# A change to a kernel

A Trainium2 kernel in Tile for eight cores. Each change is traced through the code before it is run; then its result is given, and at the end why.

## The inputs

From the reference program:

~~~python
D_MODEL = 1024
BATCH = 1
SEQ = 256
DEPTH = 1
N_META = 16
S5_GROUP = 16
S5_GROUPS = 32
S5_WIDTH = S5_GROUP * S5_GROUPS
S5_STATE = 64
DT_MIN = 0.001
DT_MAX = 0.1
HG_HEADS = 4
HG_HEAD_DIM = 128
HG_WIDTH = HG_HEADS * HG_HEAD_DIM
CHUNK = 64
N_BRANCH = 2
IN_WIDTH = S5_WIDTH + 4 * HG_WIDTH + N_BRANCH * D_MODEL
IN_SPLITS = (S5_WIDTH, S5_WIDTH + HG_WIDTH, S5_WIDTH + 2 * HG_WIDTH,
             S5_WIDTH + 3 * HG_WIDTH, S5_WIDTH + 4 * HG_WIDTH)
N_EXPERTS = 32
TOP_K = 4
D_EXPERT = D_MODEL
SWIGLU_ALPHA = 1.702
SWIGLU_LIMIT = 7.0
MOE_BLOCK = 256
EPS = 1e-6
kernel_name = "hybrid_s5_hgrn2_moe_meta"
~~~

The reference program's inputs, by name, type and shape, before any split over the cores:

~~~text
x: bfloat16 [1, 256, 1024]
meta_tokens: bfloat16 [16, 1024]
norm1_gain: bfloat16 [1, 1024]
w_in: bfloat16 [1, 1024, 4608]
s5_lambda_re: bfloat16 [1, 32, 64]
s5_lambda_im: bfloat16 [1, 32, 64]
s5_log_dt: bfloat16 [1, 32]
s5_b_re: bfloat16 [1, 32, 64, 16]
s5_b_im: bfloat16 [1, 32, 64, 16]
s5_c_re: bfloat16 [1, 32, 16, 64]
s5_c_im: bfloat16 [1, 32, 16, 64]
s5_d: bfloat16 [1, 32, 16]
s5_w_glu: bfloat16 [1, 512, 512]
hgrn_lb_logits: bfloat16 [2, 512]
hgrn_norm_gain: bfloat16 [1, 512]
w_branch_s5: bfloat16 [1, 512, 1024]
w_branch_hgrn: bfloat16 [1, 512, 1024]
w_out: bfloat16 [1, 1024, 1024]
norm2_gain: bfloat16 [1, 1024]
w_router: bfloat16 [1, 1024, 32]
b_router: bfloat16 [1, 32]
w_gate_up: bfloat16 [1, 32, 1024, 2048]
b_gate_up: bfloat16 [1, 32, 2048]
w_down: bfloat16 [1, 32, 1024, 1024]
b_down: bfloat16 [1, 32, 1024]
final_norm_gain: bfloat16 [1024]
~~~

## The kernel

This version passes the check below. Parts that the changes do not touch are left out, as marked.

~~~python
import contextlib
import math
import numpy as np
import concourse.bass as bass
from concourse.libnrt import PhysicalAddress, get_dma_mask_from_physical, logical_to_physical_core_id
from concourse import mybir
ALL = ("core_a", "core_b", "hbm")
F32 = mybir.dt.float32
BF16 = mybir.dt.bfloat16
I32 = mybir.dt.int32
U8 = mybir.dt.uint8
AF = mybir.ActivationFunctionType
OP = mybir.AluOpType
AX = mybir.AxisListType
CAP = 64
REST = 256 - CAP
RING1 = 11
RING2 = 4
T = 272
MAGIC = 12582912.0
TWO_PI = 6.2831845
SEGS = ((64, 0), (32, 512), (32, 768))
NSEG = len(SEGS)
GATHER = dict(repeat="R (q s) f -> S (R q) s f", sizes={"s": 8})
# ... lines 25 to 45 left out
def _tables():
# ... lines 47 to 56 left out
    f32 = np.concatenate(cols, 1)
    return f32, off
def kernel(tc, ins, outs):
    nc = tc.nc
# ... lines 61 to 63 left out
    V, S, G, PE, SP = nc.vector, nc.scalar, nc.gpsimd, nc.tensor, nc.sync
    def act(out, in_, func, **kw):
        return S.activation(out, in_, func, **kw)
    def tt(out, a, b, op, eng=None):
        return (eng or V).tensor_tensor(out=out, in0=a, in1=b, op=op)
    def ts(out, a, s1, s2, op0, op1=None, eng=None):
        if op1 is None:
            return (eng or V).tensor_scalar(out=out, in0=a, scalar1=s1, scalar2=None, op0=op0)
        return (eng or V).tensor_scalar(out=out, in0=a, scalar1=s1, scalar2=s2, op0=op0, op1=op1)
    def stt(out, a, s, b, op0, op1, **kw):
        return V.scalar_tensor_tensor(out=out, in0=a, scalar=s, in1=b, op0=op0, op1=op1, **kw)
    es = contextlib.ExitStack()
    with es:
# ... lines 77 to 79 left out
        def ct(shape, dt, name):
            return cp.tile(shape, dt, name=name)
        def ps(shape, name, dt=F32):
            return pp.tile(shape, dt, name=name, tag="ps")
        y1all = ct([64, 8, 256], BF16, "y1all")
        p2all = ct([128, 8, 256], BF16, "p2all")
        mall = ct([128, 8, 256], BF16, "mall")
        h1all = ct([128, 8, 256], BF16, "h1all")
        lgall = ct([128, 8, 66], F32, "lgall")
        rsall = [ct([128, 8, 2 * w], BF16, f"rsall{q}") for q, (w, _) in enumerate(SEGS)]
        h2all = [ct([128, 8 + 2 * (q == NSEG - 1), w + 2], F32, f"h2all{q}") for q, (w, _) in enumerate(SEGS)]
        vx = ct([128, 3, 128], BF16, "vx")
        exch = [vx, y1all, p2all, mall, h1all, *rsall, *h2all, lgall]
        es.enter_context(tc.manual_schedule())
        cc = es.enter_context(
            tc.collective(
                replica_groups=[list(range(8))], shared_outs=[t[:] for t in exch], sems=6 + 2 * NSEG
            )
        )
        S.preload_act_table_set("exp_and_others")
# ... lines 100 to 104 left out
        xin = ins["x"][0].rearrange("(t p) c -> t p c", p=128)
        SP.dma_start(out=xr[:, 0], in_=xin[0])
        cf = ct([128, f32np.shape[1]], F32, "cf")
        SP.dma_start(out=xr[:, 1], in_=xin[1])
        wo = ct([128, 8, 128], BF16, "wo")
        SP.dma_start(out=wo[:], in_=ins["w_out"][0].rearrange("(p s) c -> p s c", s=8))
        gq = ct([20, 128], BF16, "gq")
        S.dma_start(out=gq[16:18], in_=ins["s5_lambda_re"][0].rearrange("(j g) p -> j (g p)", j=2))
        S.dma_start(out=gq[18:20], in_=ins["s5_lambda_im"][0].rearrange("(j g) p -> j (g p)", j=2))
        xm = ct([16, 1024], BF16, "xm")
        S.dma_start(out=xm[:], in_=ins["meta_tokens"][:, :])
        S.dma_start(out=gq[0:8], in_=ins["norm1_gain"][0].rearrange("(k p) -> k p", p=128))
        S.dma_start(out=gq[8:16], in_=ins["norm2_gain"][0].rearrange("(k p) -> k p", p=128))
        ldq = ct([2, 2], BF16, "ldq")
        G.dma_start(out=ldq[:], in_=ins["s5_log_dt"][0].rearrange("(j g) -> j g", j=2))
        wglu = ct([64, 8, 64], BF16, "wglu")
        G.dma_start(out=wglu[:], in_=ins["s5_w_glu"][0].rearrange("(p s) c -> p s c", s=8))
        G.dma_start(out=cf[:], in_=t_f32[:, :])
        pid = SP.partition_id()
        pidv = V.partition_id()
        hd = (pid // 2) * 128
        own = pid * 64
        oth = hd + 64 - (pid % 2) * 64
        def swap(dst, src, sem):
            for arm in tc.SwitchCoreId([mybir.EngineType.Pool], n=128):
                peer = PhysicalAddress.from_phys(logical_to_physical_core_id(arm.logical ^ 1))
                cc.remote_dma(
                    dst, src, remote_sem=cc.sems[sem], pid=peer.pnc, routing_id=peer.rid,
                    dma_engine_mask=get_dma_mask_from_physical(arm.pa.phys, peer.phys),
                )
            cc.wait_inc(cc.sems[sem], 16, acquire=[dst])
        def C(name):
            a, b = foff[name]
            return cf[:, a:b]
        esA = contextlib.ExitStack()
        sp = esA.enter_context(tc.sbuf_pool(name="work", bufs=1))
        def wt(shape, dt, name, tag=None):
            return sp.tile(shape, dt, name=name, tag=tag or name)
        wi = wt([128, 8, 768], BF16, "wi", tag="wi")
        win = ins["w_in"][0].rearrange("(k p) c -> p k c", p=128)
        segs = [
            (0, own, 64),
            (64, 2048 + own, 64),
            (256, 1024 + hd, 128),
            (128, 512 + hd, 128),
            (640, 1536 + oth, 64),
            (704, 1536 + own, 64),
            (384, 2560 + pid * 128, 128),
            (512, 3584 + pid * 128, 128),
        ]
        br = ct([128, 2, 16], BF16, "br")
        bi = ct([128, 2, 16], BF16, "bi")
        cr_ = ct([64, 64], BF16, "cr_")
        ci_ = ct([64, 64], BF16, "ci_")
        lbq = ct([2, 128], BF16, "lbq")
        for i, (c0, src, n) in enumerate(segs):
            SP.dma_start(out=wi[:, :, c0 : c0 + n], in_=win[:, :, bass.ds(src, n)])
            if i == 2:
                SP.dma_start(out=br[:], in_=ins["s5_b_re"][0].rearrange("(j g) p h -> (g p) j h", j=2))
                SP.dma_start(out=bi[:], in_=ins["s5_b_im"][0].rearrange("(j g) p h -> (g p) j h", j=2))
            if i == 4:
                SP.dma_start(out=cr_[:], in_=ins["s5_c_re"][0].rearrange("g h p -> (g h) p"))
                SP.dma_start(out=ci_[:], in_=ins["s5_c_im"][0].rearrange("g h p -> (g h) p"))
            if i == 2:
                SP.dma_start(out=lbq[:], in_=ins["hgrn_lb_logits"][:, bass.ds(hd, 128)])
        hown = ct([128, 2, 128], BF16, "hown")
        wb = ct([128, 8, 128], BF16, "wb")
        SP.dma_start(out=wb[0:64], in_=ins["w_branch_s5"][0].rearrange("(p s) c -> p s c", s=8))
        SP.dma_start(out=wb[64:128], in_=ins["w_branch_hgrn"][0].rearrange("(p s) c -> p s c", s=8))
        wr = ct([128, 32], BF16, "wr")
        g2o = ct([128, 1], BF16, "g2o")
# ... lines 176 to 181 left out
        def late_loads():
            G.dma_start(out=wr[:], in_=ins["w_router"][0])
            G.dma_start(out=row[:, 128:160], in_=ins["b_router"][0].rearrange("(o c) -> o c", o=1))
            G.dma_start(out=bgu[:], in_=ins["b_gate_up"][0].rearrange("e (j r) -> j e r", j=8))
            o = 0
            for w, c in SEGS:
                sl = bass.ds(pidg * w + c, w)
                G.dma_start(out=bdn[:, o : o + w], in_=ins["b_down"][0][:, sl])
                G.dma_start(out=row[:, o : o + w], in_=ins["final_norm_gain"][sl].rearrange("(o c) -> o c", o=1))
                o += w
        stream, slots = [], []
        def paced(dst, src):
            d = SP.dma_start(out=dst, in_=src)
            if len(stream) >= 4:
                tc.add_manual_dep(
                    d.ins,
                    stream[-4].ins.name,
                    mybir.DependencyInfo(mybir.DependencyClass.Sync, mybir.DependencyReason.DATA),
                    reason="pace",
                )
            stream.append(d)
        def load_slot(i, pool, tag):
            e, q = divmod(i, 6)
            w = pool.tile([128, 4096], BF16, name="w", tag=tag)
# ... lines 206 to 212 left out
            elif e < 3:
                v = w[:].rearrange("p (j c) -> p j c", j=4)
                for j in range(4):
                    r = 512 * (q - 4) + 128 * j
                    paced(v[:, j, :], ins["w_down"][0, e, r : r + 128, :])
            else:
                v = w[:].rearrange("p (j c) -> p j c", j=8)
                src = ins["w_down"][0, e].rearrange("(j p) c -> p j c", p=128)
                if q == 4:
                    pieces = [(a, a + 2, 0, 512) for a in range(0, 8, 2)]
                else:
                    pieces = [(0, 4, 0, 256), (4, 8, 0, 256), (0, 4, 256, 512), (4, 6, 256, 512), (6, 8, 256, 512)]
                for a, b, c, d in pieces:
                    paced(v[:, a:b, c:d], src[:, a:b, 512 * (q - 4) + c : 512 * (q - 4) + d])
            slots.append(v)
        for i in range(RING1):
            load_slot(i, wp, "w")
        identb = ct([128, 128], BF16, "identb")
        ones = ct([128, 128], BF16, "ones")
        eps = ct([128, 1], F32, "eps")
        rmask = ct([128, T], F32, "rmask")
        warm = ct([128, 512], BF16, "warm")
        V.memset(ones[:], 1.0)
        V.memset(warm[:], 0.0)
        V.memset(eps[:], 1e-6)
        quarter = ct([128, 1], F32, "quarter")
        V.memset(quarter[:], 0.25)
        V.memset(rmask[:], 1.0)
        V.memset(rmask[:, 0:1], 0.0)
        V.memset(rmask[:, 16:272].rearrange("p (c l) -> p c l", l=32)[:, :, 0:1], 0.0)
        ssq = ct([128, 3], F32, "ssq")
        V.memset(ssq[:], 1.0)
# ... lines 245 to 251 left out
        def warm_at(tile_, n):
            w = tile_[:].rearrange("p a b -> p (a b)")
            for _ in range(n):
                PE.matmul(w, ones[:], warm[:], start=True, stop=True)
        def warm_pe(n):
            w_ps = ps([128, 512], "w_ps")
            for _ in range(n):
                PE.matmul(w_ps[:], ones[:], warm[:], start=True, stop=True)
        warm_pe(5)
        ldb = ct([2, 2, 64], BF16, "ldb")
        V.tensor_copy(out=ldb[:], in_=ldq[:].unsqueeze(2).to_broadcast([2, 2, 64]))
        gt_ps = ps([128, 22], "gt_ps", BF16)
        PE.transpose(gt_ps[:, 0:20], gq[:], identb[0:20, 0:20])
        PE.transpose(gt_ps[:, 20:22], ldb[:].rearrange("p g c -> p (g c)"), identb[0:2, 0:2])
        g12 = ct([128, 22], F32, "g12")
        warm_pe(7)
        lr, li, ldt = g12[:, 16:18], g12[:, 18:20], g12[:, 20:22]
        junk = wt([128, 1024], BF16, "junk", tag="x2b")
        junk2 = wt([128, 1024], BF16, "junk2", tag="x2a")
        s_ = {}
        def sm(name, n=2):
            s_[name] = wt([128, n], F32, "s5_" + name)
            return s_[name][:]
        dt, x_, th, e_, tx = sm("dt"), sm("x"), sm("th"), sm("e"), sm("tx")
        tu, nn, tri, trs = sm("tu"), sm("nn"), sm("tri", 6), sm("trs", 6)
# ... lines 277 to 279 left out
        act(junk[:], xr[:, 0], AF.Square, accum_out=ssq[:, 0:1])
        S.copy(out=g12[:], in_=gt_ps[:])
        act(dt, ldt, AF.Exp)
        act(junk[0:16], xm[:], AF.Square, accum_out=ssq[0:16, 2:3])
        stt(junk2[:], xr[:, 1], 1.0, xr[:, 1], OP.mult, OP.mult, accum_out=ssq[:, 1:2])
        m_, m2, rec, lrr, lii = sm("m"), sm("m2"), sm("rec"), sm("lrr"), sm("lii")
        lam_ops = [
# ... lines 287 to 310 left out
        act(tx, x_, AF.Tanh, scale=0.5)
        act(trs, tri, AF.Sin, scale=TWO_PI)
# ... lines 313 to 325 left out
        ts(em1, e_, 1.0, None, OP.add, eng=G)
        tt(em1, em1, tx, OP.mult, eng=G)
        rr = sm("rr")
        ts(rr, em1, 1.0, None, OP.add, eng=G)
        nr = sm("nr")
        tt(nr, em1, cosw, OP.mult, eng=G)
        sh2 = sm("sh2")
        tt(sh2, shw, shw, OP.mult, eng=G)
        ts(sh2, sh2, -2.0, None, OP.mult, eng=G)
        tt(nr, sh2, nr, OP.add, eng=G)
        ni = sm("ni")
        tt(ni, rr, sinw, OP.mult, eng=G)
        a1, a2, cre, cim = sm("a1"), sm("a2"), sm("cre"), sm("cim")
        a3, a4 = sm("a3"), sm("a4")
        tt(a1, nr, lrr, OP.mult, eng=G)
        tt(a2, ni, lii, OP.mult, eng=G)
        tt(a3, ni, lrr, OP.mult, eng=G)
        tt(a4, nr, lii, OP.mult, eng=G)
        tt(cre, a1, a2, OP.add, eng=G)
        tt(cim, a3, a4, OP.subtract, eng=G)
# ... lines 346 to 349 left out
        def b16(a):
            return a.unsqueeze(2).to_broadcast([128, 2, 16])
# ... lines 352 to 359 left out
        for j in range(2):
            for c, src in enumerate((bbr, bbi)):
                tt(
                    bd[:, j, c, :].rearrange("p (g h) -> p g h", g=4),
                    src[:, j, :].unsqueeze(1).to_broadcast([128, 4, 16]),
                    bm[:, j, :].unsqueeze(2).to_broadcast([128, 4, 16]),
                    OP.mult,
                    eng=G,
                )
        dsk = ct([64, 1], BF16, "dsk")
        G.dma_start(out=dsk[:], in_=ins["s5_d"][0].rearrange("g (h o) -> (g h) o", o=1))
        hgain = ct([128, 1], BF16, "hgain")
        G.dma_start(out=hgain[64:128, :], in_=ins["hgrn_norm_gain"][0].rearrange("(c o) -> c o", o=1))
        cx = wt([64, 2, 4, 64], BF16, "cx")
        for c, src in enumerate((cr_, ci_)):
            tt(
                cx[:, c],
                src[:].unsqueeze(1).to_broadcast([64, 4, 64]),
                C("cmaskC")[0:64].unsqueeze(2).to_broadcast([64, 4, 64]),
                OP.mult,
                eng=G,
            )
        asb = wt([128, 2, 128], BF16, "asb")
        G.memset(asb[:], 0.0)
        xg = wt([128, 8, T], BF16, "xg")
        tps = [ps([128, 2, T], "tp", BF16) for _ in range(4)]
        for i, (n, lo) in enumerate(((128, 16), (128, 144), (16, 0))):
            for k in range(8):
                src = xn[:, i, 128 * k : 128 * k + 128] if n == 128 else xnm[:, 128 * k : 128 * k + 128]
                PE.transpose(tps[k // 2][:, k % 2, lo : lo + n], src, identb[0:n, 0:n])
        for k in range(4):
            act(xg[:, k], tps[k // 2][:, k % 2], AF.Copy, scale=g12[:, k : k + 1])
        for k in (4, 6):
            tt(
                xg[:, k : k + 2], tps[k // 2][:],
                g12[:, k : k + 2].unsqueeze(2).to_broadcast([128, 2, T]), OP.mult,
            )
        ts(pn[:], ph[:], MAGIC, MAGIC, OP.add, OP.subtract)
        tt(ph[:], ph[:], pn[:], OP.subtract)
        def proj(c0, m, lo, name, p=None, ks=range(8)):
            p = p if p is not None else ps([m, T - lo], name)[:]
            for k in ks:
                PE.matmul(p, wi[:, k, c0 : c0 + m], xg[:, k, lo:T], start=(k == 0), stop=(k == 7))
            return p
        uo = proj(0, 128, 0, "uo")
        uT = wt([64, T], BF16, "uT")
        S.copy(out=uT[:], in_=uo[0:64, :])
        tab = wt([128, 4, T], F32, "tab")
        act(tab[:], ph[:], AF.Sin, scale=TWO_PI)
        S.preload_act_table_set("exp_and_others")
        tabb = wt([128, 4, 256], BF16, "tabb")
        lbt = ct([128, 5], F32, "lbt")
        bt_ps = ps([64, 4, 128], "bt_ps", BF16)
        for j in range(2):
            for c in range(2):
                PE.transpose(bt_ps[:, 2 * j + c, :], bd[:, j, c, :], identb[:])
        bt = wt([64, 4, 128], BF16, "bt")
        V.tensor_copy(out=bt[:], in_=bt_ps[:])
        f_ps = proj(256, 128, 0, "f_ps", ks=range(2))
        bu = []
        for i in range(4):
            b = ps([128, T], "bu")
            PE.matmul(b[:], bt[:, i, :], uT[:], start=True, stop=True)
            bu.append(b)
        lb_ps = ps([128, 1], "lb_ps")
        PE.matmul(lb_ps[:], lbq[:], pm[:], start=True, stop=True)
        act(lbt[:, 1:2], lb_ps[:], AF.Tanh, scale=0.5)
        proj(256, 128, 0, "f_ps", f_ps, range(2, 8))
        W = [wt([128, 4, T], F32, "W0", tag="bigA"), wt([128, 4, T], F32, "W1", tag="bigB")]
        for j in range(2):
            cj, sj = tab[:, 2 + j, :], tab[:, j, :]
# ... lines 431 to 434 left out
            tt(W[j][:, 3], bu[2 * j][:], sj, OP.mult)
            tt(W[j][:, 2], W[j][:, 2], W[j][:, 3], OP.subtract, eng=G)
        G.tensor_copy(out=tabb[:], in_=tab[:, :, 16:])
        thf = wt([128, T], F32, "thf")
        act(thf[:], f_ps, AF.Tanh, scale=0.5)
        tho = wt([128, 256], F32, "tho")
        act(tho[64:128], uo[64:128, 16:], AF.Tanh, scale=0.5)
        sgo = wt([128, 256], F32, "sgo")
        q_ps = proj(128, 128, 16, "q_ps")
        qT = wt([128, 256], F32, "qT")
        thq = wt([128, 256], F32, "thq")
        act(thq[:], q_ps, AF.Tanh, scale=0.5)
        ts(lbt[:, 2:3], lbt[:, 1:2], -0.25, 0.25, OP.mult, OP.add)
        ts(lbt[:, 3:4], lbt[:, 2:3], -1.0, 1.0, OP.mult, OP.add)
        ts(lbt[:, 4:5], lbt[:, 2:3], -1.0, None, OP.mult)
        fT = wt([128, T], F32, "fT")[:]
        kT = wt([128, T], F32, "kT")[:]
        ts(fT, thf[:], lbt[:, 2:3], lbt[:, 3:4], OP.mult, OP.add)
        ts(kT, thf[:], lbt[:, 4:5], lbt[:, 2:3], OP.mult, OP.add, eng=G)
        stt(sgo[64:128], tho[64:128], 1.0, uo[64:128, 16:], OP.add, OP.mult)
        stt(qT[:], thq[:], 1.0, q_ps, OP.add, OP.mult)
        zz = [wt([128, 2, T], BF16, "zz0"), wt([128, 2, T], BF16, "zz1")]
        for j in range(2):
            rb = rr[:, j : j + 1].to_broadcast([128, T])
            for c in range(2):
                V.tensor_tensor_scan(
                    out=zz[j][:, c], data0=rb, data1=W[j][:, 2 * c], initial=0.0, op0=OP.mult, op1=OP.add
                )
        v_ps = ps([128, 3, 128], "v_ps")
        for i, (n, lo) in enumerate(((128, 16), (128, 144), (16, 0))):
            for k in range(8):
                PE.matmul(
                    v_ps[0:n, i, :], xg[:, k, lo : lo + n], wi[:, k, 640:768],
                    start=(k == 0), stop=(k == 7),
                )
        vn = wt([128, 3, 128], BF16, "vn")
        S.copy(out=vn[:, 0:2], in_=v_ps[:, 0:2])
        S.copy(out=vn[0:16, 2], in_=v_ps[0:16, 2])
        swap(vx[:, 0:2].rearrange("p a b -> p (a b)"), vn[:, 0:2].rearrange("p a b -> p (a b)"), 11)
        g_ps = ps([128, 2, 256], "g_ps")
        for i in range(2):
            proj(384 + 128 * i, 128, 16, "g", g_ps[:, i, :])
        ct_ps = ps([128, 4, 64], "ct_ps", BF16)
        for c in range(2):
            for j in range(2):
# ... lines 480 to 485 left out
        nct = wt([128, 4, 64], BF16, "nct")
        S.copy(out=ctr[:], in_=ct_ps[:, 0:2, :])
        S.mul(nct[:], ct_ps[:], -1.0)
        gth = wt([128, 2, 256], F32, "gth")
        act(gth[:], g_ps[:], AF.Tanh, scale=0.5)
        hgt = wt([128, 9, T], F32, "hgt", tag="wi")
        lf, bT, e1, e2, exq, exk, exb, ro = (hgt[:, i, :] for i in range(8))
        S.preload_act_table_set("natural_log_exp_and_others")
        act(lf, fT, AF.Ln)
        late_loads()
        pr = [wt([128, 4, 256], BF16, "pr0"), wt([128, 4, 256], BF16, "pr1")]
        y_ps = ps([64, 256], "y_ps")
        n = 0
        for j in range(2):
# ... lines 500 to 504 left out
            tt(pr[j][:, 3], zi, cj, OP.mult)
            for q, w in enumerate((ctr[:, j], nct[:, j], nct[:, 2 + j], nct[:, 2 + j])):
                PE.matmul(y_ps[:], w, pr[j][:, q, :], start=(n == 0), stop=(n == 7))
                n += 1
        xo_ps = ps([128, 2, 128], "xo_ps", BF16)
        G.tensor_copy(out=hown[:], in_=xr[:, :, bass.ds(pidg * 128, 128)])
        for t in range(2):
            PE.transpose(xo_ps[:, t, :], hown[:, t, :], identb[:])
        xoT = ct([128, 256], BF16, "xoT")
        S.copy(out=xoT[:].rearrange("p (t c) -> p t c", t=2), in_=xo_ps[:])
        wrf = ct([128, 32], F32, "wrf")
        V.tensor_copy(out=g2o[:], in_=g12[:, bass.ds(pidv + 8, 1)])
        tt(wrf[:], wr[:], g2o[:].to_broadcast([128, 32]), OP.mult)
        usb = ct([128, 128], BF16, "usb")
        ts(usb[:], tcol[:, 0:128], pcol[:], None, OP.is_gt)
        am = ct([128, 4, 32], U8, "am")
        stt(
            am[:], tcol[:, 0:128].rearrange("p (c l) -> p c l", c=4), pcol[:],
            C("cmask").unsqueeze(2).to_broadcast([128, 4, 32]), OP.is_ge, OP.mult,
        )
        bone = ct([8, 8, CAP], BF16, "bone")
        V.tensor_copy(out=bone[:], in_=identb[0:8, 0:8].unsqueeze(2).to_broadcast([8, 8, CAP]))
        warm_pe(16)
        vb = wt([128, 2, 4, 128], BF16, "vb", tag="x4")
        for t in range(2):
            tt(
                vb[:, t],
                vn[:, t, :].unsqueeze(1).to_broadcast([128, 4, 128]),
                C("cmask").unsqueeze(2).to_broadcast([128, 4, 128]),
                OP.mult,
                eng=G,
            )
        V.tensor_tensor_scan(out=bT, data0=rmask[:], data1=lf, initial=0.0, op0=OP.mult, op1=OP.add)
        b3 = bT[:, 16:].rearrange("p (c l) -> p c l", l=32)
        e13 = e1[:, 0:256].rearrange("p (c l) -> p c l", l=32)
        tt(e13, b3, b3[:, :, 15:16].to_broadcast([128, 8, 32]), OP.subtract)
        ts(e1[:, 0:256], e1[:, 0:256], 80.0, -80.0, OP.min, OP.max)
        tt(
            e2[:, 16:].rearrange("p (c l) -> p c l", l=32),
            b3[:, :, 31:32].to_broadcast([128, 8, 32]), b3, OP.subtract, eng=G,
        )
        tt(e2[:, 0:16], bT[:, 15:16].to_broadcast([128, 16]), bT[:, 0:16], OP.subtract, eng=G)
        act(exq[:, 0:256], e1[:, 0:256], AF.Exp)
        act(exk[:, 0:256], e1[:, 0:256], AF.Exp, scale=-1.0)
        yf = wt([64, 256], F32, "yf")
        yc = wt([64, 256], F32, "yc")
        y3 = wt([64, 256], F32, "y3")
        stt(yf[:], uT[:, 16:], dsk[:], y_ps[:], OP.mult, OP.add)
        ts(yc[:], yf[:], -7.4, None, OP.max)
        tt(y3[:], yc[:], yc[:], OP.mult)
        ts(y3[:], y3[:], 0.044715, 1.0, OP.mult, OP.add)
        tt(y3[:], y3[:], yc[:], OP.mult)
        act(y3[:], y3[:], AF.Exp, scale=-2.0 * math.sqrt(2.0 / math.pi))
        act(y3[:], y3[:], AF.Ln, bias=1.0)
        act(y3[:], y3[:], AF.Exp, scale=-1.0)
        act(e2, e2, AF.Exp)
        act(exb[:, 0:256], bT[:, 16:], AF.Exp)
        qd = wt([128, 256], BF16, "qd")
        kd = wt([128, 256], BF16, "kd")
        qi = wt([128, 256], BF16, "qi")
        ko = wt([128, T], BF16, "ko")
        tt(qd[:], qT[:], exq[:, 0:256], OP.mult)
        tt(kd[:], kT[:, 16:], exk[:, 0:256], OP.mult)
        p1 = wt([64, 256], BF16, "p1")
        tt(p1[:], yf[:], y3[:], OP.mult)
        tt(ko[:], kT, e2, OP.mult)
        cc.remote_dma_broadcast_einops(y1all[:], p1[:], remote_sem=cc.sems[0], **GATHER)
        cc.wait_inc(cc.sems[0], 16, acquire=[y1all[:]])
        tt(qi[:], qT[:], exb[:, 0:256], OP.mult, eng=G)
        a_ps = ps([128, 2, 128], "a_ps")
        for t in range(2):
            sl = slice(128 * t, 128 * t + 128)
            PE.matmul(a_ps[:, t], kd[:, sl], qd[:, sl], start=True, stop=True)
        kot_ps = ps([128, 3, 128], "kot_ps", BF16)
        PE.transpose(kot_ps[:, 0, :], ko[:, 16:144], identb[:])
        PE.transpose(kot_ps[:, 1, :], ko[:, 144:272], identb[:])
        PE.transpose(kot_ps[0:16, 2, :], ko[:, 0:16], identb[:])
        kot = wt([128, 3, 128], BF16, "kot")
        S.copy(out=kot[0:16, 2, :], in_=kot_ps[0:16, 2, :])
        S.copy(out=kot[:, 0:2, :], in_=kot_ps[:, 0:2, :])
        for t in range(2):
            V.copy_predicated(out=asb[:, t, :], mask=am[:].rearrange("p c l -> p (c l)"), data=a_ps[:, t])
        kvm = ps([128, 128], "kvm")
        PE.matmul(kvm[:], kot[0:16, 2, :], vn[0:16, 2, :], start=True, stop=True)
        kvs = []
        for t in range(2):
            kv = ps([128, 4, 128], "kv")
            PE.matmul(
                kv[:].rearrange("p c e -> p (c e)"), kot[:, t, :],
                vb[:, t].rearrange("p c e -> p (c e)"), start=True, stop=True,
            )
            kvs.append(kv)
        st = wt([128, 8, 128], F32, "st", tag="bigA")
        sb = wt([128, 8, 128], BF16, "sb", tag="x2b")
        V.tensor_copy(out=st[:, 0], in_=kvm[:])
        exb3 = exb[:, 0:256].rearrange("p (c l) -> p c l", l=32)
        o_ps = ps([128, 256], "o_ps")
        for t in range(2):
            PE.matmul(
                o_ps[:, 128 * t : 128 * t + 128], vn[:, t, :], asb[:, t, :],
                start=(t == 0), stop=False, skip_group_check=True,
            )
        z_ps = ps([64, 256], "z_ps")
        zc = wt([64, 256], F32, "zc")
        def step(c):
            stt(st[:, c + 1], st[:, c], exb3[:, c, 31:32], kvs[c // 4][:, c % 4], OP.mult, OP.add)
        def inter(c):
            S.copy(out=sb[:, c], in_=st[:, c] if c else kvm[:])
            PE.matmul(
                o_ps[:, 32 * c : 32 * c + 32], sb[:, c], qi[:, 32 * c : 32 * c + 32],
                start=False, stop=(c == 7), skip_group_check=True,
            )
        for c in range(5):
            step(c)
            warm_pe(1)
            inter(c)
        for r in range(8):
            PE.matmul(z_ps[:], wglu[:, r, :], y1all[:, r, :], start=(r == 0), stop=(r == 7))
        for c in range(5, 8):
            if c < 7:
                step(c)
            inter(c)
        osq = wt([128, 256], BF16, "osq")
        act(osq[:], o_ps[:], AF.Square)
        os_ps = ps([128, 256], "os_ps")
        PE.matmul(os_ps[:], ones[:], osq[:], start=True, stop=True)
        p2 = wt([128, 256], BF16, "p2")
        ts(zc[:], z_ps[:], -43.0, None, OP.max)
        act(zc[:], zc[:], AF.Exp, scale=-1.0)
        act(zc[:], zc[:], AF.Ln, bias=1.0)
        act(zc[:], zc[:], AF.Exp, scale=-1.0)
        act(ro[64:128, 0:256], os_ps[64:128], AF.Ln, scale=0.25 / 128, bias=eps[64:128])
        act(ro[64:128, 0:256], ro[64:128, 0:256], AF.Exp, scale=-0.5)
        tt(p2[0:64], zc[:], p1[:], OP.mult)
        hg4 = ct([128, 1], F32, "hg4")
        ts(hg4[64:128], hgain[64:128], 0.25, None, OP.mult)
        tt(sgo[64:128], sgo[64:128], o_ps[64:128], OP.mult)
        stt(p2[64:128], sgo[64:128], hg4[64:128], ro[64:128, 0:256], OP.mult, OP.mult)
        for h in (slice(0, 64), slice(64, 128)):
            cc.remote_dma_broadcast_einops(p2all[h], p2[h], remote_sem=cc.sems[1], **GATHER)
        cc.wait_inc(cc.sems[1], 32, acquire=[p2all[:]])
        warm_pe(12)
        bs_ps = ps([128, 256], "bs_ps")
# ... lines 648 to 656 left out
        cc.remote_dma_broadcast_einops(mall[:], mg[:], remote_sem=cc.sems[2], **GATHER)
        cc.wait_inc(cc.sems[2], 16, acquire=[mall[:]])
        esA.close()
        sp = es.enter_context(tc.sbuf_pool(name="work2", bufs=1, reuse_waits="tile"))
# ... lines 661 to 686 left out
        V.tensor_copy(out=lgm[:], in_=lg_ps[:].rearrange("p t c -> p (t c)"))
# ... lines 688 to 693 left out
        cc.remote_dma_broadcast_einops(h1all[:], h1o[:], remote_sem=cc.sems[3], repeat="R p f -> S p R f")
        cc.wait_inc(cc.sems[4], 16, acquire=[lgall[:]])
        cc.wait_inc(cc.sems[3], 16, acquire=[h1all[:]])
        bg_ps = ps([128, 3, 2, 8], "bg_ps", BF16)
        for e in range(3):
# ... lines 699 to 704 left out
        V.tensor_copy(out=bgT[:], in_=bg_ps[:])
        row_ps = ps([128, 160], "row_ps")
        PE.matmul(row_ps[:], ones[0:1, :], row[:], start=True, stop=True)
        V.tensor_copy(out=gfbr[:], in_=row_ps[:])
# ... lines 709 to 731 left out
        V.tensor_copy(out=mskl[:], in_=msk[:, :, own4])
        V.tensor_copy(out=mskb[:], in_=mskl[:])
# ... lines 734 to 772 left out
        V.tensor_reduce(out=mxf[:], in_=ct_ps2[:], axis=AX.X, op=OP.max)
        V.tensor_copy(out=mxi[:], in_=mxf[:])
# ... lines 775 to 780 left out
        V.reciprocal(out=rden[:], in_=den[:])
        wtb = wt([128, 2, 32], BF16, "wtb")
        tt(wts[:], wts[:], rden[:].unsqueeze(2).to_broadcast([128, 2, 32]), OP.mult)
        V.tensor_copy(out=wtb[:], in_=wts[:])
# ... lines 785 to 817 left out
        def bias_terms():
            bt_ps2 = ps([128, 2, 128], "bt_ps2")
            for t in range(2):
                PE.matmul(bt_ps2[:, t, :], wlT[:, t, :], bdn[:], start=True, stop=True)
            for q, (w, _) in enumerate(SEGS):
                o = (0, 64, 96)[q]
                V.tensor_copy(out=h1s[q][:, 1], in_=bt_ps2[:, :, o : o + w])
        def gate_up(e, middle):
# ... lines 826 to 839 left out
            ga = sp.tile([128, 8, CAP], F32, name="ga")
            up = sp.tile([128, 8, CAP], F32, name="up")
            th_ = sp.tile([128, 8, CAP], F32, name="th_")
            hd_ = sp.tile([128, 8, CAP], BF16, name="hd_", bufs=2)
# ... lines 844 to 854 left out
        def gate_up_last(middle):
# ... lines 856 to 878 left out
            ga = sp.tile([128, 8, CAP], F32, name="ga")
            up = sp.tile([128, 8, CAP], F32, name="up")
            th_ = sp.tile([128, 8, CAP], F32, name="th_")
            hd_ = sp.tile([128, 8, CAP], BF16, name="hd_", bufs=2)
# ... lines 883 to 900 left out
            def flat(tile_, n):
                return tile_[:].rearrange("p a b c -> p (a b c)")[:, 0:n]
# ... lines 903 to 978 left out
        class Down:
            def __init__(self, e, hd_):
                self.e, self.hd, self.tmp = e, hd_, tmps[-1]
            def mm(self):
                yT = self.yT = ps([128, 8, CAP], "yT")
                for j in range(8):
                    w = slots[6 * self.e + 4 + j // 4][:, j % 4, :]
                    for m in range(8):
                        PE.matmul(
                            yT[:, m, :], w[:, 128 * m : 128 * m + 128], self.hd[:, j, :],
                            start=(j == 0 and m == 0), stop=(j == 7), skip_group_check=True,
                        )
                self.ys = sp.tile([128, 8, CAP], BF16, name="ys")
                V.tensor_copy(out=self.ys[:, 0:4], in_=yT[:, 0:4])
                S.copy(out=self.ys[:, 4:8], in_=yT[:, 4:8])
            def tr(self):
                lo = CAP * (self.e % 2)
                ty = self.ty = ps([128, 8, 128], "ty", BF16)
                for m in range(8):
                    PE.transpose(ty[lo : lo + CAP, m, :], self.ys[:, m, :], identb[:])
                yv = yes[self.e // 2][lo : lo + CAP].rearrange("p (m c) -> p m c", m=8)
                V.tensor_copy(out=yv[:, 0:4], in_=ty[lo : lo + CAP, 0:4])
                S.copy(out=yv[:, 4:8], in_=ty[lo : lo + CAP, 4:8])
        def acc(q, t):
            return accs[(q, t)][:]
        def combine(pair, ye, q, first, last):
            w, c = SEGS[q]
            for t in range(2):
                if first:
                    accs[(q, t)] = ps([128, 8 * w], "acc")
                PE.matmul(
                    acc(q, t), cw[:, pair, t, :], ye[:, c : c + 8 * w],
                    start=first, stop=last, skip_group_check=True,
                )
# ... lines 1013 to 1026 left out
            def weights(q, js):
                for j in js:
                    for m in range(ms[q]):
                        PE.matmul(
                            yT[q][:, m, :], slots[22 + q][:, j, 128 * m : 128 * m + 128], hd_[:, j, :],
                            start=(j == 0 and m == 0), stop=(j == 7), skip_group_check=True,
                        )
            def turn(q):
                for m in range(ms[q]):
                    PE.transpose(ty[q][CAP:128, m, :], ys[q][:, m, :], identb[:])
                o = 512 * q
                yv = ye[CAP:128, o : o + 128 * ms[q]].rearrange("p (m c) -> p m c", m=ms[q])
                S.copy(out=yv, in_=ty[q][CAP:128, 0 : ms[q]])
            def tokens(js):
                for j in js:
                    PE.matmul(
                        yc[CAP:128, :], hd_[:, j, :], slots[23][:, j, 256:512], start=(j == 0), stop=(j == 7)
                    )
# ... lines 1045 to 1059 left out
        def send_part(q):
            w, _ = SEGS[q]
            part = wt([128, 8, 2, w], BF16, f"part{q}", tag=("ga", "th_", "up")[q])
            for t in range(2):
                src = acc(q, t).rearrange("p (s c) -> p s c", s=8)
                (V.tensor_copy if t == (q < 2) else S.copy)(out=part[:, :, t, :], in_=src)
            cc.remote_dma_broadcast_einops(
                rsall[q][:], part[:].rearrange("p s t c -> p s (t c)"),
                remote_sem=cc.sems[5 + q], rearrange="R p S f -> S p R f",
            )
        D = [Down(0, gate_up(0, {}))]
# ... lines 1071 to 1085 left out
        def red(q, t):
            return r_ps[q][:, t, :] if q == 1 else r_ps[q][t][:]
        def partials(q):
            w = SEGS[q][0]
            cc.wait_inc(cc.sems[5 + q], 16, acquire=[rsall[q][:]])
            terms = [h1s[q][:, i].rearrange("p t c -> p (t c)") for i in range(2)]
            terms += [rsall[q][:, c, :] for c in range(8)]
# ... lines 1093 to 1124 left out
        for q, (w, _) in enumerate(SEGS):
            cc.wait_inc(cc.sems[5 + NSEG + q], 16, acquire=[h2all[q][:, 0:8]])
            w2 = SEGS[2][0]
            dst = h2all[2][:, 8 + q, w2 : w2 + 2] if q < 2 else ss3[:]
# ... lines 1129 to 1147 left out
~~~

## The check

Each version is built for the chip and then run in the instruction-level simulator with its race detector on. The run must end, and the outputs must be finite and agree with the reference within bounds. A version can fail by a data race, a semaphore race, a deadlock, NaN or inf, wrong values, a read of memory that it has not written, or a refusal by the build. The simulator fills memory that was never written with NaN and refuses most reads of bytes that still belong to an earlier tile. Tile gives a tile its slot at its first write; tiles of one tag take their slots in the order in which the code first writes them, while other ready work may be reordered; a deadlock over slots is found when the kernel is built.

## Change 1, to the kernel above

~~~diff
--- before.py
+++ after.py
@@ -88,12 +88,13 @@
         lgall = ct([128, 8, 66], F32, "lgall")
         rsall = [ct([128, 8, 2 * w], BF16, f"rsall{q}") for q, (w, _) in enumerate(SEGS)]
         h2all = [ct([128, 8 + 2 * (q == NSEG - 1), w + 2], F32, f"h2all{q}") for q, (w, _) in enumerate(SEGS)]
-        vx = ct([128, 3, 128], BF16, "vx")
-        exch = [vx, y1all, p2all, mall, h1all, *rsall, *h2all, lgall]
+        vn = ct([128, 2, 192], BF16, "vn")
+        hx = ct([128, 528], F32, "hx")
+        exch = [vn, hx, y1all, p2all, mall, h1all, *rsall, *h2all, lgall]
         es.enter_context(tc.manual_schedule())
         cc = es.enter_context(
             tc.collective(
-                replica_groups=[list(range(8))], shared_outs=[t[:] for t in exch], sems=6 + 2 * NSEG
+                replica_groups=[list(range(8))], shared_outs=[t[:] for t in exch], sems=7 + 2 * NSEG
             )
         )
         S.preload_act_table_set("exp_and_others")
@@ -122,9 +123,7 @@
         G.dma_start(out=cf[:], in_=t_f32[:, :])
         pid = SP.partition_id()
         pidv = V.partition_id()
-        hd = (pid // 2) * 128
         own = pid * 64
-        oth = hd + 64 - (pid % 2) * 64
         def swap(dst, src, sem):
             for arm in tc.SwitchCoreId([mybir.EngineType.Pool], n=128):
                 peer = PhysicalAddress.from_phys(logical_to_physical_core_id(arm.logical ^ 1))
@@ -140,25 +139,28 @@
         sp = esA.enter_context(tc.sbuf_pool(name="work", bufs=1))
         def wt(shape, dt, name, tag=None):
             return sp.tile(shape, dt, name=name, tag=tag or name)
-        wi = wt([128, 8, 768], BF16, "wi", tag="wi")
+        wi_ = wt([128, 8 * 576], BF16, "wi", tag="wi")
+        def wiv(c, n):
+            return wi_[:, 8 * c : 8 * c + 8 * n].rearrange("p (k c) -> p k c", k=8)
         win = ins["w_in"][0].rearrange("(k p) c -> p k c", p=128)
+        uo_w, fq_w, v_w = wiv(0, 128), wiv(128, 128), wiv(256, 64)
+        g_w = [wiv(320, 128), wiv(448, 128)]
         segs = [
-            (0, own, 64),
-            (64, 2048 + own, 64),
-            (256, 1024 + hd, 128),
-            (128, 512 + hd, 128),
-            (640, 1536 + oth, 64),
-            (704, 1536 + own, 64),
-            (384, 2560 + pid * 128, 128),
-            (512, 3584 + pid * 128, 128),
+            (uo_w[:, :, 0:64], own),
+            (uo_w[:, :, 64:128], 2048 + own),
+            (fq_w[:, :, 0:64], 1024 + own),
+            (fq_w[:, :, 64:128], 512 + own),
+            (v_w, 1536 + own),
+            (g_w[0], 2560 + pid * 128),
+            (g_w[1], 3584 + pid * 128),
         ]
         br = ct([128, 2, 16], BF16, "br")
         bi = ct([128, 2, 16], BF16, "bi")
         cr_ = ct([64, 64], BF16, "cr_")
         ci_ = ct([64, 64], BF16, "ci_")
-        lbq = ct([2, 128], BF16, "lbq")
-        for i, (c0, src, n) in enumerate(segs):
-            SP.dma_start(out=wi[:, :, c0 : c0 + n], in_=win[:, :, bass.ds(src, n)])
+        lbq = ct([2, 64], BF16, "lbq")
+        for i, (dst, src) in enumerate(segs):
+            SP.dma_start(out=dst, in_=win[:, :, bass.ds(src, dst.shape[2])])
             if i == 2:
                 SP.dma_start(out=br[:], in_=ins["s5_b_re"][0].rearrange("(j g) p h -> (g p) j h", j=2))
                 SP.dma_start(out=bi[:], in_=ins["s5_b_im"][0].rearrange("(j g) p h -> (g p) j h", j=2))
@@ -166,7 +168,7 @@
                 SP.dma_start(out=cr_[:], in_=ins["s5_c_re"][0].rearrange("g h p -> (g h) p"))
                 SP.dma_start(out=ci_[:], in_=ins["s5_c_im"][0].rearrange("g h p -> (g h) p"))
             if i == 2:
-                SP.dma_start(out=lbq[:], in_=ins["hgrn_lb_logits"][:, bass.ds(hd, 128)])
+                SP.dma_start(out=lbq[:], in_=ins["hgrn_lb_logits"][:, bass.ds(own, 64)])
         hown = ct([128, 2, 128], BF16, "hown")
         wb = ct([128, 8, 128], BF16, "wb")
         SP.dma_start(out=wb[0:64], in_=ins["w_branch_s5"][0].rearrange("(p s) c -> p s c", s=8))
@@ -231,10 +233,10 @@
         ones = ct([128, 128], BF16, "ones")
         eps = ct([128, 1], F32, "eps")
         rmask = ct([128, T], F32, "rmask")
-        warm = ct([128, 512], BF16, "warm")
+        warm = rmask[:, 0:256].bitcast(BF16)
         V.memset(ones[:], 1.0)
-        V.memset(warm[:], 0.0)
         V.memset(eps[:], 1e-6)
+        V.memset(vn[:, 1, 128:192], 0.0)
         quarter = ct([128, 1], F32, "quarter")
         V.memset(quarter[:], 0.25)
         V.memset(rmask[:], 1.0)
@@ -252,11 +254,11 @@
         def warm_at(tile_, n):
             w = tile_[:].rearrange("p a b -> p (a b)")
             for _ in range(n):
-                PE.matmul(w, ones[:], warm[:], start=True, stop=True)
+                PE.matmul(w, ones[:], warm, start=True, stop=True)
         def warm_pe(n):
             w_ps = ps([128, 512], "w_ps")
             for _ in range(n):
-                PE.matmul(w_ps[:], ones[:], warm[:], start=True, stop=True)
+                PE.matmul(w_ps[:], ones[:], warm, start=True, stop=True)
         warm_pe(5)
         ldb = ct([2, 2, 64], BF16, "ldb")
         V.tensor_copy(out=ldb[:], in_=ldq[:].unsqueeze(2).to_broadcast([2, 2, 64]))
@@ -396,35 +398,35 @@
             )
         ts(pn[:], ph[:], MAGIC, MAGIC, OP.add, OP.subtract)
         tt(ph[:], ph[:], pn[:], OP.subtract)
-        def proj(c0, m, lo, name, p=None, ks=range(8)):
-            p = p if p is not None else ps([m, T - lo], name)[:]
+        def proj(w, lo, name, p=None, ks=range(8)):
+            p = p if p is not None else ps([w.shape[2], T - lo], name)[:]
             for k in ks:
-                PE.matmul(p, wi[:, k, c0 : c0 + m], xg[:, k, lo:T], start=(k == 0), stop=(k == 7))
+                PE.matmul(p, w[:, k, :], xg[:, k, lo:T], start=(k == 0), stop=(k == 7))
             return p
-        uo = proj(0, 128, 0, "uo")
+        uo = proj(uo_w, 0, "uo")
         uT = wt([64, T], BF16, "uT")
         S.copy(out=uT[:], in_=uo[0:64, :])
         tab = wt([128, 4, T], F32, "tab")
         act(tab[:], ph[:], AF.Sin, scale=TWO_PI)
         S.preload_act_table_set("exp_and_others")
         tabb = wt([128, 4, 256], BF16, "tabb")
-        lbt = ct([128, 5], F32, "lbt")
+        lbt = ct([64, 5], F32, "lbt")
         bt_ps = ps([64, 4, 128], "bt_ps", BF16)
         for j in range(2):
             for c in range(2):
                 PE.transpose(bt_ps[:, 2 * j + c, :], bd[:, j, c, :], identb[:])
         bt = wt([64, 4, 128], BF16, "bt")
         V.tensor_copy(out=bt[:], in_=bt_ps[:])
-        f_ps = proj(256, 128, 0, "f_ps", ks=range(2))
+        fq = proj(fq_w, 0, "fq", ks=range(2))
         bu = []
         for i in range(4):
             b = ps([128, T], "bu")
             PE.matmul(b[:], bt[:, i, :], uT[:], start=True, stop=True)
             bu.append(b)
-        lb_ps = ps([128, 1], "lb_ps")
+        lb_ps = ps([64, 1], "lb_ps")
         PE.matmul(lb_ps[:], lbq[:], pm[:], start=True, stop=True)
         act(lbt[:, 1:2], lb_ps[:], AF.Tanh, scale=0.5)
-        proj(256, 128, 0, "f_ps", f_ps, range(2, 8))
+        proj(fq_w, 0, "fq", fq, range(2, 8))
         W = [wt([128, 4, T], F32, "W0", tag="bigA"), wt([128, 4, T], F32, "W1", tag="bigB")]
         for j in range(2):
             cj, sj = tab[:, 2 + j, :], tab[:, j, :]
@@ -435,24 +437,24 @@
             tt(W[j][:, 3], bu[2 * j][:], sj, OP.mult)
             tt(W[j][:, 2], W[j][:, 2], W[j][:, 3], OP.subtract, eng=G)
         G.tensor_copy(out=tabb[:], in_=tab[:, :, 16:])
-        thf = wt([128, T], F32, "thf")
-        act(thf[:], f_ps, AF.Tanh, scale=0.5)
+        thf = wt([64, T], F32, "thf")
+        act(thf[:], fq[0:64], AF.Tanh, scale=0.5)
+        thq = wt([64, 256], F32, "thq")
+        qT = wt([64, 256], F32, "qT")
+        act(thq[:], fq[64:128, 16:], AF.Tanh, scale=0.5)
+        S.copy(out=qT[:], in_=fq[64:128, 16:])
         tho = wt([128, 256], F32, "tho")
         act(tho[64:128], uo[64:128, 16:], AF.Tanh, scale=0.5)
         sgo = wt([128, 256], F32, "sgo")
-        q_ps = proj(128, 128, 16, "q_ps")
-        qT = wt([128, 256], F32, "qT")
-        thq = wt([128, 256], F32, "thq")
-        act(thq[:], q_ps, AF.Tanh, scale=0.5)
         ts(lbt[:, 2:3], lbt[:, 1:2], -0.25, 0.25, OP.mult, OP.add)
         ts(lbt[:, 3:4], lbt[:, 2:3], -1.0, 1.0, OP.mult, OP.add)
         ts(lbt[:, 4:5], lbt[:, 2:3], -1.0, None, OP.mult)
-        fT = wt([128, T], F32, "fT")[:]
-        kT = wt([128, T], F32, "kT")[:]
+        fT = wt([64, T], F32, "fT")[:]
+        kT = wt([64, T], F32, "kT")[:]
         ts(fT, thf[:], lbt[:, 2:3], lbt[:, 3:4], OP.mult, OP.add)
         ts(kT, thf[:], lbt[:, 4:5], lbt[:, 2:3], OP.mult, OP.add, eng=G)
         stt(sgo[64:128], tho[64:128], 1.0, uo[64:128, 16:], OP.add, OP.mult)
-        stt(qT[:], thq[:], 1.0, q_ps, OP.add, OP.mult)
+        stt(qT[:], thq[:], 1.0, qT[:], OP.add, OP.mult)
         zz = [wt([128, 2, T], BF16, "zz0"), wt([128, 2, T], BF16, "zz1")]
         for j in range(2):
             rb = rr[:, j : j + 1].to_broadcast([128, T])
@@ -460,20 +462,19 @@
                 V.tensor_tensor_scan(
                     out=zz[j][:, c], data0=rb, data1=W[j][:, 2 * c], initial=0.0, op0=OP.mult, op1=OP.add
                 )
-        v_ps = ps([128, 3, 128], "v_ps")
+        v_ps = ps([128, 3, 64], "v_ps")
         for i, (n, lo) in enumerate(((128, 16), (128, 144), (16, 0))):
             for k in range(8):
                 PE.matmul(
-                    v_ps[0:n, i, :], xg[:, k, lo : lo + n], wi[:, k, 640:768],
+                    v_ps[0:n, i, :], xg[:, k, lo : lo + n], v_w[:, k, :],
                     start=(k == 0), stop=(k == 7),
                 )
-        vn = wt([128, 3, 128], BF16, "vn")
-        S.copy(out=vn[:, 0:2], in_=v_ps[:, 0:2])
-        S.copy(out=vn[0:16, 2], in_=v_ps[0:16, 2])
-        swap(vx[:, 0:2].rearrange("p a b -> p (a b)"), vn[:, 0:2].rearrange("p a b -> p (a b)"), 11)
+        S.copy(out=vn[:, 1, 0:128].rearrange("p (t c) -> p t c", t=2), in_=v_ps[:, 0:2])
+        S.copy(out=vn[0:16, 1, 128:192], in_=v_ps[0:16, 2])
+        swap(vn[:, 0], vn[:, 1], 5 + 2 * NSEG)
         g_ps = ps([128, 2, 256], "g_ps")
         for i in range(2):
-            proj(384 + 128 * i, 128, 16, "g", g_ps[:, i, :])
+            proj(g_w[i], 16, "g", g_ps[:, i, :])
         ct_ps = ps([128, 4, 64], "ct_ps", BF16)
         for c in range(2):
             for j in range(2):
@@ -489,7 +490,8 @@
         gth = wt([128, 2, 256], F32, "gth")
         act(gth[:], g_ps[:], AF.Tanh, scale=0.5)
         hgt = wt([128, 9, T], F32, "hgt", tag="wi")
-        lf, bT, e1, e2, exq, exk, exb, ro = (hgt[:, i, :] for i in range(8))
+        lf, bT, e1, e2, exq, exk, exb = (hgt[0:64, i, :] for i in range(7))
+        ro = hgt[:, 7, :]
         S.preload_act_table_set("natural_log_exp_and_others")
         act(lf, fT, AF.Ln)
         late_loads()
@@ -512,6 +514,45 @@
             PE.transpose(xo_ps[:, t, :], hown[:, t, :], identb[:])
         xoT = ct([128, 256], BF16, "xoT")
         S.copy(out=xoT[:].rearrange("p (t c) -> p t c", t=2), in_=xo_ps[:])
+        warm_pe(16)
+        qd, kd, qi, ko = (hx[:].bitcast(BF16)[:, o : o + n] for o, n in ((0, 256), (256, 256), (512, 256), (768, T)))
+        exd = hx[:, 520:528]
+        yf = wt([64, 256], F32, "yf")
+        yc = wt([64, 256], F32, "yc")
+        y3 = wt([64, 256], F32, "y3")
+        stt(yf[:], uT[:, 16:], dsk[:], y_ps[:], OP.mult, OP.add)
+        ts(yc[:], yf[:], -7.4, None, OP.max)
+        V.tensor_tensor_scan(out=bT, data0=rmask[0:64], data1=lf, initial=0.0, op0=OP.mult, op1=OP.add)
+        b3 = bT[:, 16:].rearrange("p (c l) -> p c l", l=32)
+        e13 = e1[:, 0:256].rearrange("p (c l) -> p c l", l=32)
+        tt(e13, b3, b3[:, :, 15:16].to_broadcast([64, 8, 32]), OP.subtract)
+        ts(e1[:, 0:256], e1[:, 0:256], 80.0, -80.0, OP.min, OP.max)
+        tt(
+            e2[:, 16:].rearrange("p (c l) -> p c l", l=32),
+            b3[:, :, 31:32].to_broadcast([64, 8, 32]), b3, OP.subtract, eng=G,
+        )
+        tt(e2[:, 0:16], bT[:, 15:16].to_broadcast([64, 16]), bT[:, 0:16], OP.subtract, eng=G)
+        act(exb[:, 0:256], bT[:, 16:], AF.Exp)
+        act(exq[:, 0:256], e1[:, 0:256], AF.Exp)
+        act(exk[:, 0:256], e1[:, 0:256], AF.Exp, scale=-1.0)
+        act(e2, e2, AF.Exp)
+        tt(y3[:], yc[:], yc[:], OP.mult)
+        ts(y3[:], y3[:], 0.044715, 1.0, OP.mult, OP.add)
+        exb3 = exb[:, 0:256].rearrange("p (c l) -> p c l", l=32)
+        V.tensor_copy(out=exd[0:64].unsqueeze(2), in_=exb3[:, :, 31:32])
+        tt(qi[0:64], qT[:], exb[:, 0:256], OP.mult)
+        tt(qd[0:64], qT[:], exq[:, 0:256], OP.mult)
+        tt(kd[0:64], kT[:, 16:], exk[:, 0:256], OP.mult)
+        tt(ko[0:64], kT, e2, OP.mult)
+        swap(hx[64:128], hx[0:64], 6 + 2 * NSEG)
+        tt(y3[:], y3[:], yc[:], OP.mult)
+        act(y3[:], y3[:], AF.Exp, scale=-2.0 * math.sqrt(2.0 / math.pi))
+        act(y3[:], y3[:], AF.Ln, bias=1.0)
+        act(y3[:], y3[:], AF.Exp, scale=-1.0)
+        p1 = wt([64, 256], BF16, "p1")
+        tt(p1[:], yf[:], y3[:], OP.mult)
+        cc.remote_dma_broadcast_einops(y1all[:], p1[:], remote_sem=cc.sems[0], **GATHER)
+        cc.wait_inc(cc.sems[0], 16, acquire=[y1all[:]])
         wrf = ct([128, 32], F32, "wrf")
         V.tensor_copy(out=g2o[:], in_=g12[:, bass.ds(pidv + 8, 1)])
         tt(wrf[:], wr[:], g2o[:].to_broadcast([128, 32]), OP.mult)
@@ -524,53 +565,16 @@
         )
         bone = ct([8, 8, CAP], BF16, "bone")
         V.tensor_copy(out=bone[:], in_=identb[0:8, 0:8].unsqueeze(2).to_broadcast([8, 8, CAP]))
-        warm_pe(16)
         vb = wt([128, 2, 4, 128], BF16, "vb", tag="x4")
         for t in range(2):
-            tt(
-                vb[:, t],
-                vn[:, t, :].unsqueeze(1).to_broadcast([128, 4, 128]),
-                C("cmask").unsqueeze(2).to_broadcast([128, 4, 128]),
-                OP.mult,
-                eng=G,
-            )
-        V.tensor_tensor_scan(out=bT, data0=rmask[:], data1=lf, initial=0.0, op0=OP.mult, op1=OP.add)
-        b3 = bT[:, 16:].rearrange("p (c l) -> p c l", l=32)
-        e13 = e1[:, 0:256].rearrange("p (c l) -> p c l", l=32)
-        tt(e13, b3, b3[:, :, 15:16].to_broadcast([128, 8, 32]), OP.subtract)
-        ts(e1[:, 0:256], e1[:, 0:256], 80.0, -80.0, OP.min, OP.max)
-        tt(
-            e2[:, 16:].rearrange("p (c l) -> p c l", l=32),
-            b3[:, :, 31:32].to_broadcast([128, 8, 32]), b3, OP.subtract, eng=G,
-        )
-        tt(e2[:, 0:16], bT[:, 15:16].to_broadcast([128, 16]), bT[:, 0:16], OP.subtract, eng=G)
-        act(exq[:, 0:256], e1[:, 0:256], AF.Exp)
-        act(exk[:, 0:256], e1[:, 0:256], AF.Exp, scale=-1.0)
-        yf = wt([64, 256], F32, "yf")
-        yc = wt([64, 256], F32, "yc")
-        y3 = wt([64, 256], F32, "y3")
-        stt(yf[:], uT[:, 16:], dsk[:], y_ps[:], OP.mult, OP.add)
-        ts(yc[:], yf[:], -7.4, None, OP.max)
-        tt(y3[:], yc[:], yc[:], OP.mult)
-        ts(y3[:], y3[:], 0.044715, 1.0, OP.mult, OP.add)
-        tt(y3[:], y3[:], yc[:], OP.mult)
-        act(y3[:], y3[:], AF.Exp, scale=-2.0 * math.sqrt(2.0 / math.pi))
-        act(y3[:], y3[:], AF.Ln, bias=1.0)
-        act(y3[:], y3[:], AF.Exp, scale=-1.0)
-        act(e2, e2, AF.Exp)
-        act(exb[:, 0:256], bT[:, 16:], AF.Exp)
-        qd = wt([128, 256], BF16, "qd")
-        kd = wt([128, 256], BF16, "kd")
-        qi = wt([128, 256], BF16, "qi")
-        ko = wt([128, T], BF16, "ko")
-        tt(qd[:], qT[:], exq[:, 0:256], OP.mult)
-        tt(kd[:], kT[:, 16:], exk[:, 0:256], OP.mult)
-        p1 = wt([64, 256], BF16, "p1")
-        tt(p1[:], yf[:], y3[:], OP.mult)
-        tt(ko[:], kT, e2, OP.mult)
-        cc.remote_dma_broadcast_einops(y1all[:], p1[:], remote_sem=cc.sems[0], **GATHER)
-        cc.wait_inc(cc.sems[0], 16, acquire=[y1all[:]])
-        tt(qi[:], qT[:], exb[:, 0:256], OP.mult, eng=G)
+            for h in range(2):
+                tt(
+                    vb[:, t, :, 64 * h : 64 * h + 64],
+                    vn[:, h, 64 * t : 64 * t + 64].unsqueeze(1).to_broadcast([128, 4, 64]),
+                    C("cmask").unsqueeze(2).to_broadcast([128, 4, 64]),
+                    OP.mult,
+                    eng=G,
+                )
         a_ps = ps([128, 2, 128], "a_ps")
         for t in range(2):
             sl = slice(128 * t, 128 * t + 128)
@@ -585,7 +589,7 @@
         for t in range(2):
             V.copy_predicated(out=asb[:, t, :], mask=am[:].rearrange("p c l -> p (c l)"), data=a_ps[:, t])
         kvm = ps([128, 128], "kvm")
-        PE.matmul(kvm[:], kot[0:16, 2, :], vn[0:16, 2, :], start=True, stop=True)
+        PE.matmul(kvm[:], kot[0:16, 2, :], vn[0:16, :, 128:192], start=True, stop=True)
         kvs = []
         for t in range(2):
             kv = ps([128, 4, 128], "kv")
@@ -597,17 +601,18 @@
         st = wt([128, 8, 128], F32, "st", tag="bigA")
         sb = wt([128, 8, 128], BF16, "sb", tag="x2b")
         V.tensor_copy(out=st[:, 0], in_=kvm[:])
-        exb3 = exb[:, 0:256].rearrange("p (c l) -> p c l", l=32)
         o_ps = ps([128, 256], "o_ps")
         for t in range(2):
-            PE.matmul(
-                o_ps[:, 128 * t : 128 * t + 128], vn[:, t, :], asb[:, t, :],
-                start=(t == 0), stop=False, skip_group_check=True,
-            )
+            for h in range(2):
+                PE.matmul(
+                    o_ps[64 * h : 64 * h + 64, 128 * t : 128 * t + 128],
+                    vn[:, h, 64 * t : 64 * t + 64], asb[:, t, :],
+                    start=(t == 0), stop=False, skip_group_check=True,
+                )
         z_ps = ps([64, 256], "z_ps")
         zc = wt([64, 256], F32, "zc")
         def step(c):
-            stt(st[:, c + 1], st[:, c], exb3[:, c, 31:32], kvs[c // 4][:, c % 4], OP.mult, OP.add)
+            stt(st[:, c + 1], st[:, c], exd[:, c : c + 1], kvs[c // 4][:, c % 4], OP.mult, OP.add)
         def inter(c):
             S.copy(out=sb[:, c], in_=st[:, c] if c else kvm[:])
             PE.matmul(
~~~

### Trace

1. The hunks in order.
- Shared tiles: `vx` goes; `vn` [128,2,192] and `hx` [128,528] enter `exch`; `sems` rises to 7 + 2*NSEG.
- `hd` and `oth` go; `wi` becomes flat `wi_` with views, and each core loads 64 f, q and v columns.
- `lbq` becomes [2,64].
- `warm` becomes a bf16 view of `rmask`; a memset of `vn[:, 1, 128:192]` is added.
- `proj` takes a view; f and q share the PSUM tile `fq`; `lbt`, `thf`, `thq`, `qT`, `fT`, `kT` have 64 partitions.
- `v_ps` narrows; `vn` is swapped on semaphore 11.
- The decay chain runs on partitions 0:64; `qd, kd, qi, ko, exd` live in `hx`, swapped on semaphore 12.
- `vb`, `kvm`, `o_ps` and `step` read the exchanged tiles.

2. Semaphores. NSEG is 3, so there are 13, indices 0 to 12. Fixed uses are 0 to 4, `5 + q` gives 5 to 7, and `5 + NSEG + q` gives 8 to 10. The swaps take 11 and 12. Does any other increment meet either wait? Each gets one remote DMA from one peer (`arm.logical ^ 1`) and one wait of 16. None is shared.

3. Weights. Widths are 128+128+64+128+128 = 576. `wiv(256, 64)` spans elements 2048:2560, `wiv(320, 128)` 2560:3584, and `wiv(448, 128)` 3584:4608. The views abut and fill 4608. The seven loads cover them: two halves each of `uo_w` and `fq_w`, then `v_w`, then both `g_w`. Every column that `proj` reads is loaded. `hgt` shares tag "wi": 9*272*4 = 9792 B against 9216 B, so the slot shrinks from 12288. Its first write, `act(lf, ...)`, comes after the last `proj(g_w[i], ...)` in code.

4. `warm`. `rmask[:, 0:256]` is 1024 B, 512 bf16 columns, matching `w_ps`. All of `rmask` is memset before `warm_pe(5)`. Halves of 1.0 and 0.0 in fp32 are 0x3f80 or 0x0000 as bf16, so the products are finite. Does a nonzero warm result reach an output? `w_ps` is never read. No caller of `warm_at` is printed, its matmuls carry `start=True` and a later starting group overwrites; nothing printed relies on zeros.

5. `fq`. Columns are f then q, so `fq[0:64]` is f and `fq[64:128]` is q. `act(thq[:], fq[64:128, 16:], ...)` reads PSUM from partition 64 and writes SBUF from 0, both quadrant starts. `stt(qT[:], thq[:], 1.0, qT[:], ...)` has both SBUF inputs in quadrant 0, so the Trainium skill's VectorE hang condition does not arise. It reads what `S.copy` wrote. One PSUM tile (`q_ps`) disappears and none is added.

6. First swap. Are all sent bytes of `vn[:, 1]` written? Columns 0:128 come from `S.copy` of `v_ps[:, 0:2]`; 128:192 come from the memset, with rows 0:16 overwritten. Yes. The peer writes `vn[:, 0]`, which nothing local writes, in a pool whose tile has no reuse. Slot 0 is the peer's half and slot 1 the core's own, the old order of `oth` then `own`, so `o_ps[64:128]` still holds the core's own columns.

7. Second swap. `hx` in bf16 elements: qd 0:256, kd 256:512, qi 512:768, ko 768:1040; 1040 bf16 is 520 fp32, and `exd` is 520:528. That fills 528 exactly. Writers on 0:64: `tt` for all four, `tensor_copy` for `exd` ([64,8,1] on both sides). All precede `swap(hx[64:128], hx[0:64], 12)`. Can the peer's write land on bytes still in local use? Local writes stay in 0:64, and the DMA reads 0:64; readers of 64:128 (a_ps, transposes, inter, step) follow `acquire=[dst]`. No overlapping pair remains unordered.

8. Order of d. Each core has its own d first and the peer's second, so the order differs within a pair. `a_ps` contracts over d with kd and qd alike. `kot` transposes to the same d order; `st` has d on partitions, scaled by `exd` in that order, and contracted with `qi`. The permutation cancels.

9. `kvm`: the moving operand `vn[0:16, :, 128:192]` is [16,2,64], 128 elements at two strides, against a [128,128] output. Does the builder demand equal rank? Counts match, and an access pattern of three dims encodes; no printed rule refuses it. It is the one operand form left unverified. Values: the peer half then the own half, as `vb` has it (h=0 to columns 0:64).

10. `o_ps` accumulation. t=0, h=0 starts on partitions 0:64, clearing the bits of quadrants 0 and 1 in the bank; t=0, h=1 starts on 64:128, clearing 2 and 3. t=1 has no start and finds columns 128:256 clear, so it overwrites. The `inter(c)` matmuls then add over all 128 partitions with bits set. The Trainium skill's PSUM page makes the zero region bank × written quadrants, so h=1 does not disturb h=0. These are column tiles on disjoint partitions, which that page allows in one bank.

11. Deadlock. Pool: swap 12 waits for the peer's V and S work, which needs swap 11 at most; the gather of `p1` follows on every core. V: `exd` needs S's `exb`, which needs V's `bT`, earlier in order. S: `e2` needs G's subtractions, queued before the swap. V's `yf` needs `y_ps`, finished on PE before `warm_pe(16)`. No cycle.

12. Moved reads. `rmask[0:64]` suits the 64-row scan. `exb3` is defined before use and replaced by `exd` in `step`. `ro` keeps 128 partitions, used at 64:128. `hown` is read from `xr` on G before `vb` is written. `hd` and `oth` have no remaining printed reader. `p1` is written before its broadcast.

13. Space. Constants: +2112 (hx), vn 768 for vx 768, −1024 (warm), −128 (lbq): about +1 KiB; the work pool loses several KiB. The later pool's total cannot be formed.

14. Weighing. No certain fault was found. The riskiest new access is the peer's write into `hx[64:128]`, closed by `cc.wait_inc(cc.sems[sem], 16, acquire=[dst])` on an unshared semaphore with local writes confined to 0:64. Residual risk lies in builder acceptance of the `kvm` operand and in later space. The forecast is a pass.

Verdict before the run: it passes the check (chance of passing: 80 in 100).

### Result

The version passed the check.

## Why change 1 passed

A near version produced NaN or inf:

~~~text
concourse.bass_interp.WorkerFailure: Worker process crashed during simulation: 5 (exit code 1), 6 (exit code 1), 8 (exit code 1)
Worker 5 raised bass_rust.NonfiniteError: hx_115 has 2 nan elements, 0.002959280303030303%
(The other workers' errors are in this exception's `raised`, and on stderr.)
~~~

From that version to this one:

~~~diff
--- before.py
+++ after.py
@@ -90,5 +90,5 @@
         h2all = [ct([128, 8 + 2 * (q == NSEG - 1), w + 2], F32, f"h2all{q}") for q, (w, _) in enumerate(SEGS)]
         vn = ct([128, 2, 192], BF16, "vn")
-        hx = ct([128, 1056], BF16, "hx")
+        hx = ct([128, 528], F32, "hx")
         exch = [vn, hx, y1all, p2all, mall, h1all, *rsall, *h2all, lgall]
         es.enter_context(tc.manual_schedule())
@@ -516,6 +516,6 @@
         S.copy(out=xoT[:].rearrange("p (t c) -> p t c", t=2), in_=xo_ps[:])
         warm_pe(16)
-        qd, kd, qi, ko = (hx[:, o : o + n] for o, n in ((0, 256), (256, 256), (512, 256), (768, T)))
-        exd = hx[:, 1040:1056].bitcast(F32)
+        qd, kd, qi, ko = (hx[:].bitcast(BF16)[:, o : o + n] for o, n in ((0, 256), (256, 256), (512, 256), (768, T)))
+        exd = hx[:, 520:528]
         yf = wt([64, 256], F32, "yf")
         yc = wt([64, 256], F32, "yc")
~~~

The easiest place to break is the mixed payload of `hx`: bf16 `qd, kd, qi, ko` in elements 0:1040 and the fp32 `exd` behind them, moved by one `swap(hx[64:128], hx[0:64], 6 + 2 * NSEG)`.

The near version declared `hx` as `[128, 1056]` BF16 and made `exd` with `.bitcast(F32)`. Its message counts 2 NaN at 0.00295928%, which gives 67584 elements, that is 64 × 1056: one half of `hx`, counted as bf16. The access is not named; it is likely the swap's source. Each partition has 8 `exd` values, so 512 low fp32 halves were read as bf16. Of 65536 patterns 254 are NaN, so about 2 are expected, although each `exd` is finite.

`hx = ct([128, 528], F32, "hx")` prevents this. `exd = hx[:, 520:528]` is then tested as real fp32. Two bf16 neighbours form one fp32 whose exponent comes from the upper one, so finite bf16 values cannot make a NaN there. All 528 words of rows 0:64 are written before the swap.

The finite test goes by the dtype of the view that is read; the swap reads `hx[0:64]` with no bitcast, so here that is the tile's declared dtype, which fits the message's count. The rest of the exchange is held by the unshared semaphore 12 and `acquire=[dst]`.

On a chip. No chip run of this version is shown, and a pass in the simulator leaves that open.

The trace in hindsight. The forecast was right. One clause of step 11 is false: Pool does not wait in swap 12 for the peer's V and S work. The send waits for this core's own writes of `hx[0:64]`, and `cc.wait_inc` as called here holds no engine, while later accesses of `hx[64:128]` on this core wait for the peer's data; the conclusion that there is no cycle stands. Step 7 came closest: it shows that all 528 words are written and that reads of `hx[64:128]` follow the wait. It missed the risk the near run exposes, that the finite test reads the payload in the dtype of the swap's view, which takes no bitcast and so has the tile's declared dtype, so step 14, which did rank the swap's write as riskiest, weighed only its ordering and not the dtype of its payload. Step 4 did reason about fp32 halves seen as bf16, but only for `rmask`, whose halves 0x3f80 and 0x0000 are finite.

The result settles the two doubts left open: the build accepts the `kvm` operand `vn[0:16, :, 128:192]`, and the later pool fits. Whether `warm_at` has callers, and that pool's total, rested on left-out lines.

To carry over. When a change packs bf16 and fp32 values into one exchanged tile, check the dtype of the view through which the exchange reads it, which is the tile's declared dtype where the read takes no bitcast: under bf16 the low half of a finite fp32 can count as NaN, while finite bf16 pairs viewed as fp32 stay finite.
